# A change to a kernel

A Trainium2 kernel in Tile for eight cores. Each change is traced through the code before it is run; then its result is given, and at the end why.

## The inputs

From the reference program:

~~~python
D_MODEL = 1024
BATCH = 1
SEQ = 512
DEPTH = 2
DEC_BATCH = 1
DEC_SEQ = 256
PAST_LEN = 128
ATT_HEADS = 4
ATT_QK_DIM = 64
ATT_V_DIM = 128
ATT_WIDTH = ATT_HEADS * ATT_V_DIM
LSTM_HEADS = 4
LSTM_QK_DIM = 64
LSTM_V_DIM = 128
LSTM_WIDTH = LSTM_HEADS * LSTM_V_DIM
MIX_WIDTH = ATT_WIDTH + LSTM_WIDTH
N_GATES = 4 * LSTM_HEADS
COL_WIDTHS = (ATT_HEADS * 2 * ATT_QK_DIM,
              ATT_HEADS * 2 * ATT_QK_DIM,
              ATT_WIDTH,
              LSTM_HEADS * LSTM_QK_DIM,
              LSTM_HEADS * LSTM_QK_DIM,
              LSTM_WIDTH,
              LSTM_WIDTH,
              N_GATES)
IN_WIDTH = 512 + 512 + 512 + 256 + 256 + 512 + 512 + 16
V_COLS = ((1024, 1536), (2048, 2560))
D_FF = 2816
CONV_WIDTH = 3
Q_BLOCK = 128
CHUNK = 128
ALPHA = (2 * DEPTH) ** 0.25
BETA = (8 * DEPTH) ** -0.25
EPS = 1e-5
kernel_name = "hybrid_diffattn_mlstm_encoder"
_drawn_inputs = setup_float32
def setup_float32(seed: int = 0) -> dict:
    key = jax.random.key(0)
    ks = jax.random.split(key, 20)
    f32 = jnp.float32
    nrm = lambda k, shape: jax.random.normal(k, shape, f32)
    col = jnp.arange(IN_WIDTH)
    v_mask = ((col >= V_COLS[0][0]) & (col < V_COLS[0][1])) | ((col >= V_COLS[1][0]) & (col < V_COLS[1][1]))
    col_scale = jnp.where(v_mask, BETA, 1.0).astype(f32)
    w_in = nrm(ks[2], (DEPTH, D_MODEL, IN_WIDTH)) * (D_MODEL ** -0.5) * col_scale
    f_off = jnp.linspace(3.0, 6.0, LSTM_HEADS, dtype=f32)
    zero_h = jnp.zeros((LSTM_HEADS,), f32)
    gate_off = jnp.concatenate([zero_h, f_off, zero_h, f_off])
    gate_bias = gate_off + 0.1 * nrm(ks[3], (DEPTH, N_GATES))
    return {
        "x_prompt": nrm(ks[0], (BATCH, SEQ, D_MODEL)),
        "x_sample": nrm(ks[1], (DEC_BATCH, DEC_SEQ, D_MODEL)),
        "w_in": w_in,
        "gate_bias": gate_bias,
        "lam_q1": 0.1 * nrm(ks[4], (DEPTH, ATT_QK_DIM)),
        "lam_k1": 0.1 * nrm(ks[5], (DEPTH, ATT_QK_DIM)),
        "lam_q2": 0.1 * nrm(ks[6], (DEPTH, ATT_QK_DIM)),
        "lam_k2": 0.1 * nrm(ks[7], (DEPTH, ATT_QK_DIM)),
        "att_norm_g": 1.0 + 0.02 * nrm(ks[8], (DEPTH, ATT_WIDTH)),
        "lstm_norm_g": 1.0 + 0.02 * nrm(ks[9], (DEPTH, LSTM_WIDTH)),
        "w_out": nrm(ks[10], (DEPTH, MIX_WIDTH, D_MODEL)) * (MIX_WIDTH ** -0.5) * BETA,
        "ln1_g": 1.0 + 0.02 * nrm(ks[11], (DEPTH, D_MODEL)),
        "ln1_b": 0.02 * nrm(ks[12], (DEPTH, D_MODEL)),
        "w_gu": nrm(ks[13], (DEPTH, D_MODEL, 2 * D_FF)) * (D_MODEL ** -0.5) * BETA,
        "conv_w": nrm(ks[14], (DEPTH, CONV_WIDTH, D_FF)) * (CONV_WIDTH ** -0.5),
        "conv_b": 0.02 * nrm(ks[15], (DEPTH, D_FF)),
        "w_down": nrm(ks[16], (DEPTH, D_FF, D_MODEL)) * (D_FF ** -0.5) * BETA,
        "ln2_g": 1.0 + 0.02 * nrm(ks[17], (DEPTH, D_MODEL)),
        "ln2_b": 0.02 * nrm(ks[18], (DEPTH, D_MODEL)),
    }
def setup_float32(seed=0):
    import zlib
    import numpy as np
    out = dict(_drawn_inputs(seed))
    spreads = {}
    factors = {'lam_q1': 4.501,
     'lam_q2': 2.992,
     'lam_k2': 2.793,
     'att_norm_g': 8.0,
     'lstm_norm_g': 8.0,
     'conv_b': 8.0}
    for name, (base, spread) in spreads.items():
        noise = np.random.default_rng([zlib.crc32(name.encode()), seed]).standard_normal(out[name].shape)
        drawn = base * np.exp(spread * noise) if base else spread * noise
        out[name] = __import__('jax').numpy.asarray(drawn.astype(out[name].dtype))
    for name, factor in factors.items():
        out[name] = (out[name] * factor).astype(out[name].dtype)
    return out
def setup_inputs():
    return {k: jnp.asarray(v).astype(jnp.bfloat16) for k, v in setup_float32(0).items()}
~~~

## The kernel

This version passes the check below. Parts that the changes do not touch are left out, as marked.

~~~python
import math
import numpy as np
import concourse.bass as bass
from concourse import mybir
BF = mybir.dt.bfloat16
F32 = mybir.dt.float32
I32 = mybir.dt.int32
ACT = mybir.ActivationFunctionType
OP = mybir.AluOpType
AX = mybir.AxisListType
NCORES = 8
GROUPS = [list(range(NCORES))]
D = 1024
KD = 8
DEPTH = 2
FFC = 352
ALPHA = (2 * DEPTH) ** 0.25
EPS = 1e-5
NEG = -1.0e30
SEQS = {"A": 512, "B": 256}
FBLK = ((0, 128), (128, 128), (256, 96))
TOEP = 896
NSC = 48
def input_shard_spec():
    c8 = ("core_a", "core_b", "hbm")
    return {
        "conv_w": (None, None, c8),
        "conv_b": (None, c8),
    }
# ... lines 30 to 53 left out
def kernel(tc, ins, outs):
# ... lines 55 to 63 left out
    with ExitStack() as es:
        cst = es.enter_context(tc.sbuf_pool(name="cst", bufs=1))
        wp = es.enter_context(tc.sbuf_pool(name="wp", bufs=1))
        wd = es.enter_context(tc.sbuf_pool(name="wd", bufs=1))
        xp = es.enter_context(tc.sbuf_pool(name="xp", bufs=1))
        sp = es.enter_context(tc.sbuf_pool(name="sp", bufs=2))
        pp = es.enter_context(tc.psum_pool(name="pp", bufs=3))
        loads = []
        gate = dict(on=None)
        def load(out, in_, eng=None, chain=True, depth=4):
            ins_ = (eng or nc.sync).dma_start(out=out, in_=in_)
            if gate["on"] is not None:
                tc.add_manual_dep(
                    ins_.ins,
                    gate["on"].ins.name,
                    mybir.DependencyInfo(mybir.DependencyClass.Sync, mybir.DependencyReason.DATA),
                    reason="load after",
                )
                gate["on"] = None
            if chain:
                if len(loads) >= depth:
                    tc.add_manual_dep(
                        ins_.ins,
                        loads[-depth].ins.name,
                        mybir.DependencyInfo(mybir.DependencyClass.Sync, mybir.DependencyReason.DATA),
                        reason="pace the loads",
                    )
                loads.append(ins_)
            return ins_
        xin = {"A": ins["x_prompt"][0], "B": ins["x_sample"][0]}
        wt = {0: {}, 1: {}}
        def load_in(l, chain=True, between=None):
            w = ins["w_in"][l].rearrange("(k p) f -> p k f", p=128)
            wq = wp.tile([128, KD, 128], BF, name="wq")
            wk = wp.tile([128, KD, 128], BF, name="wk")
            wv = wp.tile([128, KD, 258], BF, name="wv")
            wg = wp.tile([128, KD, 16], BF, name="wg")
            load(wg[:], w[:, :, 3072:3088], chain=chain)
            if between:
                between()
            load(wv[:, :, 128:256], w[:, :, bass.ds(2048 + hid * 128, 128)], chain=chain)
            load(wv[:, :, 0:128], w[:, :, bass.ds(1024 + hid * 128, 128)], chain=chain)
            load(wk[:, :, 0:64], w[:, :, bass.ds(512 + pid * 64, 64)], chain=chain)
            load(wk[:, :, 64:128], w[:, :, bass.ds(1792 + hid * 64, 64)], chain=chain)
            load(wq[:, :, 0:64], w[:, :, bass.ds(pid * 64, 64)], chain=chain)
            load(wq[:, :, 64:128], w[:, :, bass.ds(1536 + hid * 64, 64)], chain=chain)
            wt[l].update(wq=wq, wk=wk, wv=wv, wg=wg)
        def load_lo(l):
            lo = wp.tile([128, KD, 512], BF, name="wlo")
            src = ins["w_in"][l].rearrange("(k p) f -> p k f", p=128)[:, :, 2560:3072]
            for q in range(2):
                load(lo[:, 4 * q : 4 * q + 4, :], src[:, 4 * q : 4 * q + 4, :])
            wt[l]["wlo"] = lo
        def load_out(l):
            wo = wp.tile([128, KD, D], BF, name="wo", tag="wo")
            src = ins["w_out"][l].rearrange("(k p) f -> p k f", p=128)
            for q in range(4):
                load(wo[:, 2 * q : 2 * q + 2, :], src[:, 2 * q : 2 * q + 2, :])
            wt[l]["wo"] = wo
        def load_gu(l):
            gu = wp.tile([128, KD, 2 * FFC], BF, name="wgu")
            src = ins["w_gu"][l].rearrange("(k p) f -> p k f", p=128)
            for q in range(2):
                load(gu[:, 4 * q : 4 * q + 4, 0:FFC], src[:, 4 * q : 4 * q + 4, bass.ds(pid * FFC, FFC)])
                load(gu[:, 4 * q : 4 * q + 4, FFC:], src[:, 4 * q : 4 * q + 4, bass.ds(2816 + pid * FFC, FFC)])
            wt[l]["wgu"] = gu
        def load_down(l):
            wdn = wd.tile([128, NCORES, 3, D], BF, name="wdn", tag="wdn")
            for r in range(NCORES):
                rows = ins["w_down"][l][r * FFC : (r + 1) * FFC]
                load(wdn[:, r, 0:2, :], rows[0:256].rearrange("(b p) f -> p b f", p=128))
                load(wdn[0:96, r, 2, :], rows[256:352])
            wt[l]["wdn"] = wdn
        window = dict(kind=None, ops=[], load=None)
        sets = {ACT.Exp: "natural_log_exp_and_others", ACT.Ln: "natural_log_exp_and_others", ACT.Gelu: "gelu_and_others"}
        def after(ins_, prev):
            tc.add_manual_dep(
                ins_.ins,
                prev.ins.name,
                mybir.DependencyInfo(mybir.DependencyClass.NoSync, mybir.DependencyReason.DATA),
                reason="activation table order",
            )
        def activation(out, in_, func, **kw):
            kind = sets[func]
            if window["kind"] != kind:
                ld = nc.scalar.preload_act_table_set(kind)
                for o in window["ops"]:
                    after(ld, o)
                window.update(kind=kind, ops=[], load=ld)
            ins_ = nc.scalar.activation(out, in_, func, **kw)
            after(ins_, window["load"])
            window["ops"].append(ins_)
            return ins_
        ident = cst.tile([128, 128], F32, name="ident")
        load(ident[:], ident_t[:, :], chain=False)
        xall = wd.tile([128, 6, D], BF, name="xall", tag="wdn")
        xnat = {"A": xall[:, 0:4], "B": xall[:, 4:6]}
        for b in range(2):
            load(xall[:, 4 + b], xin["B"][b * 128 : b * 128 + 128], eng=nc.scalar, chain=False)
        small = cst.tile([128, NSC], F32, name="small")
        gbias = cst.tile([128, 32], BF, name="gbias")
        def load_small():
            load(small[:], small_t[bass.ds(pid * 128, 128), :], chain=False)
            load(gbias[:], ins["gate_bias"].rearrange("l d -> (l d)").partition_broadcast(128), chain=False)
        load_in(0, chain=False, between=load_small)
        for b in range(4):
            load(xall[:, b], xin["A"][b * 128 : b * 128 + 128], chain=False)
        big = cst.tile([128, 2 * TOEP], F32, name="big")
        load(big[:], big_t[bass.ds(pid * 128, 128), :], chain=False)
        alibi = big[:, 0:TOEP]
        cmask = big[:, TOEP:]
        lamv = sp.tile([128, 4, 128], BF, name="lamv", tag="hgAt", bufs=1)
        for i, nm in enumerate(("lam_q1", "lam_k1", "lam_q2", "lam_k2")):
            load(lamv[:, i, :], ins[nm].rearrange("l d -> (l d)").partition_broadcast(128), chain=False)
        vec = sp.tile([12, D], BF, name="vec", tag="foB", bufs=1)
        nc.gpsimd.memset(vec[:], 0.0)
        for i, nm in enumerate(("ln1_g", "ln1_b", "ln2_g", "ln2_b")):
            load(vec[2 * i : 2 * i + 2, :], ins[nm][:, :], chain=False)
        load(vec[8:10, 0:512], ins["att_norm_g"][:, :], chain=False)
        load(vec[10:12, 0:512], ins["lstm_norm_g"][:, :], chain=False)
        cvec = cst.tile([8, FFC], BF, name="cvec")
        load(cvec[0:6, :], ins["conv_w"].rearrange("l j f -> (l j) f"), chain=False)
        load(cvec[6:8, :], ins["conv_b"][:, :], chain=False)
        load_lo(0)
        load_out(0)
        load_gu(0)
        identb = cst.tile([128, 128], BF, name="identb")
        nc.vector.tensor_copy(identb[:], ident[:])
        onesb_mean = cst.tile([128, 128], BF, name="onesb_mean")
        nc.vector.memset(onesb_mean[:], 1.0 / D)
        onesb_am = cst.tile([128, 128], BF, name="onesb_am")
        nc.vector.memset(onesb_am[:], -ALPHA / D)
        epst = cst.tile([128, 1], F32, name="epst")
        nc.vector.memset(epst[:], EPS)
        onesb_hd = cst.tile([128, 128], BF, name="onesb_hd")
        nc.vector.memset(onesb_hd[:], 1.0 / 128)
        onesb = cst.tile([128, 128], BF, name="onesb")
        nc.vector.memset(onesb[:], 1.0)
        ones6 = cst.tile([6, 128], F32, name="ones6")
        nc.vector.memset(ones6[:], 1.0)
        ones1 = cst.tile([128, 1], BF, name="ones1")
        nc.vector.memset(ones1[:], 1.0)
        alpha_id = cst.tile([128, 2, 128], BF, name="alpha_id")
        alpha_hi = float(np.float32(np.round(ALPHA * 128) / 128))
        nc.vector.tensor_scalar(out=alpha_id[:, 0, :], in0=ident[:], scalar1=alpha_hi, scalar2=None, op0=OP.mult)
        nc.vector.tensor_scalar(out=alpha_id[:, 1, :], in0=ident[:], scalar1=ALPHA - alpha_hi, scalar2=None, op0=OP.mult)
        fsend = {}
        for s in ("B", "A"):
            fsend[s] = cst.tile([128, NCORES, 3, SEQS[s] // NCORES], BF, name=f"fsend{s}")
            nc.gpsimd.memset(fsend[s][96:128, :, 2, :], 0.0)
        dsc = small[:, 0:1]
        dinv = small[:, 1:2]
        evy = {}
        xb = {}
        def x_transpose(s):
            evy[s] = sp.tile([128, KD, SEQS[s]], BF, name=f"evy{s}", bufs=1)
            for b in range(SEQS[s] // 128):
                tps = pp.tile([128, KD, 128], BF, name="tps", tag="mm")
                for k in range(KD):
                    nc.tensor.transpose(tps[:, k, :], xnat[s][:, b, k * 128 : (k + 1) * 128], identb[:])
                half = KD // 2
                nc.vector.tensor_copy(evy[s][:, 0:half, b * 128 : b * 128 + 128], tps[:, 0:half, :])
                nc.scalar.copy(evy[s][:, half:, b * 128 : b * 128 + 128], tps[:, half:, :])
                yield
            tl = SEQS[s] // NCORES
            xb[s] = sp.tile([128, KD, tl], BF, name=f"xb{s}")
            nc.gpsimd.tensor_copy(xb[s][:], evy[s][:, :, bass.ds(pidg * tl, tl)])
            yield
        gb = cst.tile([128, 2, 2], F32, name="gb")
        def gate_bias_cols():
            gtmp = cst.tile([128, 16], F32, name="gtmp")
            for l in range(DEPTH):
                for q in range(2):
                    nc.vector.tensor_tensor(
                        out=gtmp[:], in0=gbias[:, l * 16 : l * 16 + 16], in1=small[:, 2 + 16 * q : 18 + 16 * q], op=OP.mult
                    )
                    nc.vector.tensor_reduce(out=gb[:, l, q : q + 1], in_=gtmp[:], axis=AX.X, op=OP.add)
        vecT = cst.tile([128, KD, 12], F32, name="vecT")
        vecB = cst.tile([128, KD, 12], BF, name="vecB")
        convT = cst.tile([128, 3, 8], F32, name="convT")
        coef = cst.tile([128, 2], F32, name="coef")
        gain = cst.tile([128, 2, 2, 4], F32, name="gain")
        def lambdas():
            lprod = sp.tile([128, 2, 128], F32, name="lprod", tag="tf", bufs=4)
            nc.vector.tensor_tensor(out=lprod[:], in0=lamv[:, 0:4:2, :], in1=lamv[:, 1:4:2, :], op=OP.mult)
            lsum = cst.tile([128, 2, 2], F32, name="lsum")
            nc.vector.tensor_reduce(
                out=lsum[:], in_=lprod[:].rearrange("p a (l d) -> p a l d", l=2), axis=AX.X, op=OP.add
            )
            lexp = cst.tile([128, 2, 2], F32, name="lexp")
            activation(lexp[:], lsum[:], ACT.Exp)
            lam = cst.tile([128, 2], F32, name="lam")
            nc.vector.tensor_tensor(out=lam[:], in0=lexp[:, 0, :], in1=lexp[:, 1, :], op=OP.subtract)
            for l in range(DEPTH):
                li = 0.8 - 0.6 * math.exp(-0.3 * l)
                nc.vector.tensor_scalar(
                    out=coef[:, l : l + 1], in0=lam[:, l : l + 1], scalar1=li, scalar2=-1.0, op0=OP.add, op1=OP.mult
                )
                nc.vector.scalar_tensor_tensor(
                    out=coef[:, l : l + 1], in0=coef[:, l : l + 1], scalar=dsc, in1=dinv, op0=OP.mult, op1=OP.add
                )
        def channel_vectors():
            vps = pp.tile([128, KD, 12], BF, name="vps", tag="tp", bufs=1)
            for k in range(KD):
                nc.tensor.transpose(vps[:, k, :], vec[0:12, k * 128 : (k + 1) * 128], identb[0:12, 0:12])
            nc.vector.tensor_copy(vecT[:], vps[:])
            nc.vector.tensor_copy(vecB[:], vps[:])
            cps = pp.tile([128, 3, 8], BF, name="cps", tag="tp", bufs=1)
            for i, (o, n) in enumerate(FBLK):
                nc.tensor.transpose(cps[0:n, i, :], cvec[0:8, o : o + n], identb[0:8, 0:8])
            nc.vector.memset(convT[:], 0.0)
            nc.vector.tensor_copy(convT[:, 0:2, :], cps[:, 0:2, :])
            nc.vector.tensor_copy(convT[0:96, 2, :], cps[0:96, 2, :])
            for l in range(DEPTH):
                li = 0.8 - 0.6 * math.exp(-0.3 * l)
                nc.vector.tensor_scalar(
                    out=gain[:, l, 0, :], in0=vecT[:, 0:4, 8 + l], scalar1=1.0 - li, scalar2=None, op0=OP.mult
                )
                nc.vector.tensor_copy(gain[:, l, 1, :], vecT[:, 0:4, 10 + l])
        def gate_weights(l):
            w = wt[l]
            for q in range(2):
                t = sp.tile([128, KD, 16], F32, name="gwt", bufs=1)
                gw = nc.vector.tensor_tensor(
                    out=t[:],
                    in0=w["wg"][:],
                    in1=small[:, 2 + 16 * q : 18 + 16 * q].unsqueeze(1).to_broadcast([128, KD, 16]),
                    op=OP.mult,
                )
                if l:
                    after(gw, mark["fsend", l - 1, "A"])
                r = sp.tile([128, KD], F32, name="gwr", bufs=1)
                nc.vector.tensor_reduce(out=r[:], in_=t[:], axis=AX.X, op=OP.add)
                nc.vector.tensor_copy(w["wv"][:, :, 256 + q], r[:])
        state = {"A": {}, "B": {}}
        mark = {}
        def project(l, s):
            n = SEQS[s]
            nb = n // 128
            w = wt[l]
            ev = evy[s]
            G = sp.tile([128, 2, nb], F32, name=f"G{s}", bufs=1)
            v = sp.tile([128, nb, 256], BF, name=f"v{s}", bufs=1)
            state[s].update(v=v, G=G)
            for b in range(nb):
                ps = pp.tile([128, 512], F32, name=f"pv{s}", tag="mm")
                for k in range(KD):
                    mm = nc.tensor.matmul(
                        ps[:, 0:258], ev[:, k, b * 128 : b * 128 + 128], w["wv"][:, k, :], start=k == 0, stop=k == KD - 1
                    )
                    mark.setdefault(("in", l, s), mm)
                nc.scalar.copy(v[:, b, :], ps[:, 0:256])
                nc.vector.tensor_tensor(out=G[:, :, b], in0=ps[:, 256:258], in1=gb[:, l, :], op=OP.add)
                yield
            kT = sp.tile([128, n], BF, name=f"kT{s}", bufs=1)
            qT = sp.tile([128, n], BF, name=f"qT{s}", bufs=1)
            state[s].update(kT=kT, qT=qT)
            for dst, nm in ((kT, "wk"), (qT, "wq")):
                ps = pp.tile([128, 512], F32, name=f"p{nm}{s}", tag="mm")
                for k in range(KD):
                    nc.tensor.matmul(ps[:, 0:n], w[nm][:, k, :], ev[:, k, :], start=k == 0, stop=k == KD - 1)
                if nm == "wk":
                    nc.vector.tensor_copy(dst[:], ps[:, 0:n])
                else:
                    nc.scalar.mul(dst[:], ps[:, 0:n], 0.125)
                yield
        def gates(s):
            n = SEQS[s] // 128
            G = state[s]["G"]
            ab = sp.tile([128, n], F32, name=f"g_ab{s}", bufs=1)
            nc.scalar.activation(ab[:], G[:, 1, :], ACT.Abs)
            ex = sp.tile([128, n], F32, name=f"g_ex{s}", bufs=1)
            activation(ex[:], ab[:], ACT.Exp, scale=-1.0)
            ln = sp.tile([128, n], F32, name=f"g_ln{s}", bufs=1)
            activation(ln[:], ex[:], ACT.Ln, bias=1.0)
            lf = sp.tile([128, n], F32, name=f"g_lf{s}", bufs=1)
            nc.vector.scalar_tensor_tensor(out=lf[:], in0=G[:, 1, :], scalar=0.0, in1=ln[:], op0=OP.min, op1=OP.subtract)
            tp = pp.tile([n, 2, 128], F32, name=f"g_tp{s}", tag="sm", bufs=2)
# ... lines 342 to 344 left out
            row = sp.tile([n, 2, 128], F32, name=f"g_row{s}", bufs=1)
# ... lines 346 to 348 left out
            bf_ = sp.tile([n, 128], F32, name=f"g_bf{s}", bufs=1)
            nc.vector.tensor_tensor_scan(out=bf_[:], data0=ones6[0:n, :], data1=lfr, initial=0.0, op0=OP.mult, op1=OP.add)
            tot = bf_[:, 127:128]
            pre = pp.tile([n, 2], F32, name=f"g_pre{s}", tag="sm", bufs=2)
            nc.tensor.matmul(pre[:, 0:1], small[0:n, 34 : 34 + n], tot, start=True, stop=True)
            t1 = sp.tile([n, 128], F32, name=f"g_t1{s}", bufs=1)
# ... lines 355 to 357 left out
            B = sp.tile([n, 128], F32, name=f"g_B{s}", bufs=1)
            nc.vector.scalar_tensor_tensor(out=B[:], in0=bf_[:], scalar=pre[:, 0:1], in1=t1[:], op0=OP.add, op1=OP.add)
            u = sp.tile([n, 128], F32, name=f"g_u{s}", bufs=1)
            nc.vector.tensor_tensor(out=u[:], in0=igr, in1=B[:], op=OP.subtract)
            cf = sp.tile([n, 128], F32, name=f"g_cf{s}", bufs=1)
            nc.vector.tensor_tensor_scan(out=cf[:], data0=u[:], data1=u[:], initial=NEG, op0=OP.max, op1=OP.max)
            cb = sp.tile([n, 128], F32, name=f"g_cb{s}", bufs=1)
# ... lines 365 to 368 left out
            dg = sp.tile([n, n], F32, name=f"g_dg{s}", bufs=1)
            nc.vector.tensor_scalar(out=dg[:], in0=ident[0:n, 0:n], scalar1=cf[:, 127:128], scalar2=None, op0=OP.mult)
            bm = pp.tile([n, n], F32, name=f"g_bm{s}", tag="sm", bufs=2)
            nc.tensor.matmul(bm[:], ones6[0:n, 0:n], dg[:], start=True, stop=True)
            bmm = sp.tile([n, n], F32, name=f"g_bmm{s}", bufs=1)
            nc.vector.tensor_tensor(out=bmm[:], in0=bm[:], in1=small[0:n, 40 : 40 + n], op=OP.add)
            cpre = sp.tile([n, 1], F32, name=f"g_cpre{s}", bufs=1)
            nc.vector.tensor_reduce(out=cpre[:], in_=bmm[:], axis=AX.X, op=OP.max)
            yield
            df = sp.tile([n, 128], F32, name=f"g_df{s}", bufs=1)
            nc.vector.tensor_tensor(out=df[:], in0=cb[:], in1=cf[:], op=OP.subtract)
            nc.vector.scalar_tensor_tensor(out=df[:], in0=df[:], scalar=small[0:n, 0:1], in1=cf[:], op0=OP.mult, op1=OP.add)
            nc.vector.tensor_scalar(out=df[:], in0=df[:], scalar1=cpre[:], scalar2=-1.0, op0=OP.max, op1=OP.mult)
            rr = sp.tile([n, 2, 128], F32, name=f"g_rr{s}", bufs=1)
            nc.vector.tensor_tensor(out=rr[:, 0, :], in0=df[:], in1=B[:], op=OP.min)
            nc.vector.tensor_tensor(out=rr[:, 1, :], in0=rr[:, 0, :], in1=B[:], op=OP.subtract)
            yield
            up = pp.tile([128, 2, n], F32, name=f"g_up{s}", tag="sm", bufs=2)
            nc.tensor.matmul(up[:, 0, :], u[:], ident[0:n, 0:n], start=True, stop=True)
            nc.tensor.matmul(up[:, 1, :], rr[:, 1, :], ident[0:n, 0:n], start=True, stop=True)
            ucol = sp.tile([128, n], F32, name=f"g_ucol{s}", bufs=1)
            nc.vector.tensor_copy(ucol[:], up[:, 0, :])
            ecol = sp.tile([128, n], F32, name=f"g_ecol{s}", bufs=1)
            activation(ecol[:], up[:, 1, :], ACT.Exp)
            state[s].update(ucol=ucol, ecol=ecol, rr=rr)
            yield
        def mixers(l, s):
            n = SEQS[s]
            nb = n // 128
            tl = n // NCORES
            st = state[s]
            rr = st["rr"]
            send = sp.tile([128, NCORES, 2, tl], BF, name=f"msend{s}", bufs=1)
            rb = pp.tile([128, 512], F32, name="rb", tag="sc", bufs=2)
# ... lines 403 to 406 left out
            rbs = sp.tile([128, 512], F32, name="m_rbs", tag="mt", bufs=5)
            nc.scalar.copy(rbs[:, 0:n], rb[:, 0:n])
            mt = []
            for sb in range(nb):
                t = sp.tile([128, 512], F32, name="m_t", tag="mt", bufs=5)
# ... lines 412 to 414 left out
            pT = sp.tile([128, nb, n], BF, name=f"pT{s}", tag=f"pT{s}", bufs=1)
            sq = sp.tile([128, nb, n], BF, name=f"sq{s}", tag=f"sq{s}", bufs=1)
            pend = []
            def tail(qb, p, sm, pe, ps2):
                rc = sp.tile([128, 1], F32, name="a_rc")
                nc.vector.reciprocal(rc[:], sm[:])
                nc.vector.tensor_scalar(
                    out=p[:, 0:n], in0=p[:, 0:n], scalar1=rc[:], scalar2=coef[:, l : l + 1], op0=OP.mult, op1=OP.mult
                )
                tp = pp.tile([128, 4, 128], BF, name="a_tp", tag="tp", bufs=1)
                for kb in range(nb):
                    nc.tensor.transpose(tp[:, kb, :], p[:, kb * 128 : kb * 128 + 128], identb[:])
                nc.vector.tensor_tensor(out=sq[:, qb, :], in0=ps2[:, 0:n], in1=pe[:, 0:n], op=OP.mult)
                eng = nc.scalar.copy if qb % 2 == 0 else nc.vector.tensor_copy
                eng(pT[:, :, qb * 128 : qb * 128 + 128], tp[:, 0:nb, :])
            for qb in range(nb):
                o = 384 - 128 * qb
                blk = slice(qb * 128, qb * 128 + 128)
                ps = pp.tile([128, 512], F32, name="sc", tag="sc", bufs=2)
                nc.tensor.matmul(ps[:, 0:n], st["qT"][0:64, blk], st["kT"][0:64, :], start=True, stop=True)
                nt = sp.tile([128, 512], F32, name="a_nt", tag="tf", bufs=4)
                mx = sp.tile([128, 1], F32, name="a_mx")
# ... lines 437 to 440 left out
                p = sp.tile([128, 512], BF, name="a_p", bufs=2)
                sm = sp.tile([128, 1], F32, name="a_sm")
                activation(p[:, 0:n], nt[:, 0:n], ACT.Exp, scale=-1.0, bias=mx[:], accum_out=sm[:])
                pe = sp.tile([128, 512], F32, name="m_pe", tag="tf", bufs=4)
# ... lines 445 to 447 left out
                ps2 = pp.tile([128, 512], F32, name="kq", tag="sc", bufs=2)
# ... lines 449 to 453 left out
            den = pp.tile([128, 4], F32, name="den", tag="sm", bufs=2)
# ... lines 455 to 459 left out
            dd = sp.tile([128, 4], F32, name="m_dd")
            nc.scalar.activation(dd[:, 0:nb], den[:, 0:nb], ACT.Abs)
            num = pp.tile([128, 4, 128], F32, name="num", tag="mm")
# ... lines 463 to 469 left out
            hn = sp.tile([128, 4, 128], BF, name="m_hn", bufs=1)
            nc.vector.tensor_tensor(
                out=hn[:, 0:nb, :], in0=num[:, 0:nb, :], in1=dd[:, 0:nb].unsqueeze(2).to_broadcast([128, nb, 128]), op=OP.mult
            )
            ops = pp.tile([128, 512], F32, name="ops", tag="mm")
            for kb in range(nb):
                nc.tensor.matmul(ops[:, 0:n], st["v"][:, kb, 0:128], pT[:, kb, :], start=kb == 0, stop=kb == nb - 1)
            nc.scalar.copy(send[:, :, 0, :], ops[:, 0:n].rearrange("p (r t) -> p r t", t=tl))
            tp = pp.tile([128, 4, 128], BF, name="m_tp", tag="tp", bufs=1)
            for jb in range(nb):
                nc.tensor.transpose(tp[:, jb, :], hn[:, jb, :], identb[:])
            nc.vector.tensor_copy(send[:, :, 1, :], tp[:, 0:nb, :].rearrange("p b (r t) -> p (b r) t", t=tl))
            st["send"] = send
            yield
        def alltoall(dst, src):
            with tc.collective(replica_groups=GROUPS, shared_outs=[dst], sems=1) as cc:
                (recv,) = cc.sems
                inc = cc.remote_dma_broadcast_einops(dst, src, remote_sem=recv, rearrange="R p S f -> S p R f")
                cc.wait_inc(recv, inc, acquire=[dst], expected_ns=2000)
        def allgather(dst, src, pattern="R p f -> S p R f"):
            with tc.collective(replica_groups=GROUPS, shared_outs=[dst], sems=1) as cc:
                (recv,) = cc.sems
                inc = cc.remote_dma_broadcast_einops(dst, src, remote_sem=recv, repeat=pattern)
                cc.wait_inc(recv, inc, acquire=[dst], expected_ns=3000)
        def mix_exchange(s):
            tl = SEQS[s] // NCORES
            got = sp.tile([128, NCORES, 2, tl], BF, name=f"mgot{s}", bufs=1)
            alltoall(got[:].rearrange("p r a t -> p r (a t)"), state[s]["send"][:].rearrange("p r a t -> p r (a t)"))
            state[s]["got"] = got
        def ogate(l, s):
            tl = SEQS[s] // NCORES
            ps = pp.tile([128, 4, tl], F32, name="ogp", tag="mm")
            for h in range(4):
                for k in range(KD):
                    nc.tensor.matmul(
                        ps[:, h, :], wt[l]["wlo"][:, k, h * 128 : h * 128 + 128], xb[s][:, k, :], start=k == 0, stop=k == KD - 1
                    )
            e = sp.tile([128, 4, tl], F32, name=f"oe{s}", bufs=1)
            nc.vector.tensor_scalar(out=e[:], in0=ps[:], scalar1=-80.0, scalar2=None, op0=OP.max)
            activation(e[:], e[:], ACT.Exp, scale=-1.0)
            activation(e[:], e[:], ACT.Ln, bias=1.0)
            activation(e[:], e[:], ACT.Exp, scale=-1.0)
            gg = sp.tile([128, 4, tl], F32, name=f"gg{s}", bufs=1)
            nc.vector.tensor_tensor(
                out=gg[:], in0=e[:], in1=gain[:, l, 1, :].unsqueeze(2).to_broadcast([128, 4, tl]), op=OP.mult
            )
            state[s]["gg"] = gg
        def rsqrt(out, v):
            activation(v, v, ACT.Ln, bias=epst[:])
            activation(out, v, ACT.Exp, scale=-0.5)
        def residual(s):
            tl = SEQS[s] // NCORES
            mp = pp.tile([128, 2, 64], F32, name=f"xm{s}", tag="sm", bufs=2)
            for k in range(KD):
                nc.tensor.matmul(mp[:, 0, 0:tl], onesb_am[:], xb[s][:, k, :], start=k == 0, stop=k == KD - 1)
            nm = sp.tile([128, tl], BF, name=f"nm{s}", bufs=1)
            nc.vector.tensor_copy(nm[:], mp[:, 0, 0:tl])
            yp = pp.tile([128, KD, tl], F32, name="yp", tag="mm")
            state[s].update(yp=yp, nm=nm)
            residual_half(s, 0)
        def residual_half(s, h):
            tl = SEQS[s] // NCORES
            yp = state[s]["yp"]
            sl = slice(4 * h, 4 * h + 4)
            flat = yp[:, sl, :].rearrange("p k t -> p (k t)")
            xflat = xb[s][:, sl, :].rearrange("p k t -> p (k t)")
            nc.tensor.matmul(flat, alpha_id[:, 0, :], xflat, start=True, stop=False)
            nc.tensor.matmul(flat, alpha_id[:, 1, :], xflat, start=False, stop=False)
            nc.tensor.matmul(
                yp[:, sl, :], identb[:], state[s]["nm"][:].unsqueeze(1).to_broadcast([128, 4, tl]), start=False, stop=False
            )
        def half_done(s, h):
            st = state[s]
            tl = SEQS[s] // NCORES
            if h == 0:
                st["zb"] = sp.tile([128, KD, tl], BF, name=f"zb{s}", tag=f"w1{s}", bufs=1)
                st["zq"] = sp.tile([128, KD, tl], BF, name=f"zq{s}", tag=f"w2{s}", bufs=1)
            sl = slice(4 * h, 4 * h + 4)
            nc.scalar.activation(st["zq"][:, sl, :], st["yp"][:, sl, :], ACT.Square)
            nc.vector.tensor_copy(st["zb"][:, sl, :], st["yp"][:, sl, :])
        def layer_norm(l, which, s):
            tl = SEQS[s] // NCORES
            shp = [128, KD, tl]
            gi = (0 if which == 1 else 4) + l
            t = state[s]
            mp = pp.tile([128, 2, 64], F32, name=f"lnst{s}", tag="sm", bufs=2)
            for i, src in ((0, "zb"), (1, "zq")):
                for k in range(KD):
                    nc.tensor.matmul(mp[:, i, 0:tl], onesb_mean[:], t[src][:, k, :], start=k == 0, stop=k == KD - 1)
            mu = sp.tile([128, tl], BF, name=f"ln_mu{s}", bufs=1)
            nc.vector.tensor_copy(mu[:], mp[:, 0, 0:tl])
            m2 = sp.tile([128, tl], F32, name=f"ln_m2{s}", bufs=1)
            nc.vector.tensor_tensor(out=m2[:], in0=mu[:], in1=mu[:], op=OP.mult)
            va = sp.tile([128, tl], F32, name=f"ln_va{s}", bufs=1)
            nc.vector.tensor_tensor(out=va[:], in0=mp[:, 1, 0:tl], in1=m2[:], op=OP.subtract)
            nc.vector.tensor_scalar(out=va[:], in0=va[:], scalar1=0.0, scalar2=None, op0=OP.max)
            rs = sp.tile([128, tl], BF, name=f"ln_rs{s}", bufs=1)
            rsqrt(rs[:], va[:])
            zc = sp.tile(shp, BF, name=f"ln_zc{s}", tag=f"hg{s}t", bufs=1)
            nc.vector.tensor_tensor(out=zc[:], in0=t["zb"][:], in1=mu[:].unsqueeze(1).to_broadcast(shp), op=OP.subtract)
            zn = sp.tile(shp, BF, name=f"ln_zn{s}", tag=f"w3{s}", bufs=1)
            nc.vector.tensor_tensor(
                out=zn[:], in0=zc[:], in1=vecB[:, :, gi].unsqueeze(2).to_broadcast(shp), op=OP.mult
            )
            nc.vector.tensor_tensor(out=zc[:], in0=zn[:], in1=rs[:].unsqueeze(1).to_broadcast(shp), op=OP.mult)
            xo = sp.tile(shp, BF, name=f"xb{s}")
            nc.vector.tensor_tensor(
                out=xo[:], in0=zc[:], in1=vecB[:, :, gi + 2].unsqueeze(2).to_broadcast(shp), op=OP.add
            )
            xb[s] = xo
        def gather_x(s):
            ev = sp.tile([128, KD, SEQS[s]], BF, name=f"evy{s}", bufs=1)
            allgather(ev[:], xb[s][:], "R p k t -> S p k (R t)")
            evy[s] = ev
        def out_proj(l, s):
            tl = SEQS[s] // NCORES
            got = state[s]["got"]
            residual(s)
            yield
            gv = got[:].rearrange("p (h j) a t -> p h j (a t)", j=2)
            x = sp.tile([128, 4, 2 * tl], BF, name=f"hx{s}", tag=f"w1{s}", bufs=1)
            nc.vector.tensor_tensor(out=x[:], in0=gv[:, :, 0, :], in1=gv[:, :, 1, :], op=OP.add)
            sq = sp.tile([128, 4, 2 * tl], BF, name=f"hsq{s}", tag=f"w2{s}", bufs=1)
            nc.scalar.activation(sq[:], x[:], ACT.Square)
            nq = 8 * tl // 128
            ms = pp.tile([128, 4], F32, name="ms", tag="sm", bufs=2)
            sqf = sq[:].rearrange("p h t -> p (h t)")
            for q in range(nq):
                nc.tensor.matmul(ms[:, q : q + 1], sqf[:, q * 128 : q * 128 + 128], onesb_hd[:, 0:1], start=True, stop=True)
            xg = sp.tile([128, 4, 2 * tl], F32, name=f"hg{s}", tag=f"hg{s}t", bufs=1)
            nc.vector.tensor_tensor(
                out=xg[:, :, 0:tl], in0=x[:, :, 0:tl], in1=gain[:, l, 0, :].unsqueeze(2).to_broadcast([128, 4, tl]), op=OP.mult
            )
            rc = sp.tile([128, nq], F32, name=f"hrc{s}", bufs=1)
            activation(rc[:], ms[:, 0:nq], ACT.Ln, bias=epst[:])
            activation(rc[:], rc[:], ACT.Exp, scale=-0.5)
            r = pp.tile([128, 512], F32, name="hr", tag="mm")
            for q in range(nq):
                dg = sp.tile([128, 128], BF, name="h_dg", bufs=3)
                nc.vector.tensor_scalar(out=dg[:], in0=identb[:], scalar1=rc[:, q : q + 1], scalar2=None, op0=OP.mult)
                nc.tensor.matmul(r[:, q * 128 : q * 128 + 128], onesb[:], dg[:], start=True, stop=True)
            nc.vector.tensor_tensor(out=xg[:, :, tl:], in0=x[:, :, tl:], in1=state[s]["gg"][:], op=OP.mult)
            mx = sp.tile([128, 2, 4, tl], BF, name=f"mix{s}", tag=f"w3{s}", bufs=1)
            nc.vector.tensor_tensor(
                out=mx[:].rearrange("p a h t -> p h a t"),
                in0=xg[:].rearrange("p h (a t) -> p h a t", a=2),
                in1=r[:, 0 : 8 * tl].rearrange("p (h a t) -> p h a t", h=4, a=2),
                op=OP.mult,
            )
            yield
            yp = state[s]["yp"]
            mv = mx[:].rearrange("p a h t -> p (a h) t")
            for dk in range(KD):
                for k in range(KD):
                    nc.tensor.matmul(
                        yp[:, dk, :], wt[l]["wo"][:, k, dk * 128 : dk * 128 + 128], mv[:, k, :], start=False, stop=k == KD - 1 and dk % 4 == 3
                    )
                if dk % 4 == 3:
                    half_done(s, dk // 4)
                    if dk == 3:
                        residual_half(s, 1)
            yield
            layer_norm(l, 1, s)
            yield
        def ffn_up(l, s):
            n = SEQS[s]
            tl = n // NCORES
            ev = evy[s]
            w = wt[l]["wgu"]
            send = fsend[s]
            for i, (o, m) in enumerate(FBLK):
                gp = pp.tile([128, 512], F32, name="gp", tag="mm")
                for k in range(KD):
                    mm = nc.tensor.matmul(gp[0:m, 0:n], w[:, k, o : o + m], ev[:, k, :], start=k == 0, stop=k == KD - 1)
                    mark.setdefault(("up", l, s), mm)
                c = sp.tile([128, 512], F32, name="f_c", tag="tf", bufs=4)
                nc.scalar.activation(
                    c[0:m, 0:n], gp[0:m, 0:n], ACT.Identity,
                    scale=convT[0:m, i, 3 * l + 1 : 3 * l + 2], bias=convT[0:m, i, 6 + l : 7 + l],
                )
                nc.vector.scalar_tensor_tensor(
                    out=c[0:m, 1:n], in0=gp[0:m, 0 : n - 1], scalar=convT[0:m, i, 3 * l : 3 * l + 1], in1=c[0:m, 1:n],
                    op0=OP.mult, op1=OP.add,
                )
                nc.vector.scalar_tensor_tensor(
                    out=c[0:m, 0 : n - 1], in0=gp[0:m, 1:n], scalar=convT[0:m, i, 3 * l + 2 : 3 * l + 3], in1=c[0:m, 0 : n - 1],
                    op0=OP.mult, op1=OP.add,
                )
                g = sp.tile([128, 512], F32, name="f_g", tag="tf", bufs=4)
                activation(g[0:m, 0:n], c[0:m, 0:n], ACT.Gelu)
                yield
                upp = pp.tile([128, 512], F32, name="upp", tag="mm")
                for k in range(KD):
                    nc.tensor.matmul(
                        upp[0:m, 0:n], w[:, k, FFC + o : FFC + o + m], ev[:, k, :], start=k == 0, stop=k == KD - 1
                    )
                mark["fsend", l, s] = nc.vector.tensor_tensor(
                    out=send[0:m, :, i, :],
                    in0=upp[0:m, 0:n].rearrange("p (r t) -> p r t", t=tl),
                    in1=g[0:m, 0:n].rearrange("p (r t) -> p r t", t=tl),
                    op=OP.mult,
                )
                yield
        def ffn_exchange(s):
            got = sp.tile([128, NCORES, 3, SEQS[s] // NCORES], BF, name=f"fgot{s}", bufs=1)
            alltoall(got[:].rearrange("p r a t -> p r (a t)"), fsend[s][:].rearrange("p r a t -> p r (a t)"))
            state[s]["fgot"] = got
        def ffn_down(l, s):
            got = state[s]["fgot"]
            w = wt[l]["wdn"]
            residual(s)
            yp = state[s]["yp"]
            for dk in range(KD):
                i = 0
                for r in range(NCORES):
                    for b, (o, m) in enumerate(FBLK):
                        mm = nc.tensor.matmul(
                            yp[:, dk, :], w[0:m, r, b, dk * 128 : dk * 128 + 128], got[0:m, r, b, :],
                            start=False, stop=i == 3 * NCORES - 1 and dk % 4 == 3,
                        )
                        mark.setdefault(("down", l, s), mm)
                        i += 1
                if dk % 4 == 3:
                    half_done(s, dk // 4)
                    if dk == 3:
                        residual_half(s, 1)
                    yield
            layer_norm(l, 2, s)
            yield
        def finish(s):
            tl = SEQS[s] // NCORES
            op = pp.tile([64, KD, 128], BF, name="fop", tag="tp", bufs=1)
            for k in range(KD):
                nc.tensor.transpose(op[0:tl, k, :], xb[s][:, k, :], identb[:])
            o = sp.tile([tl, D], BF, name=f"fo{s}", tag="hgAt" if s == "A" else "foB", bufs=1)
            nc.vector.tensor_copy(o[:, 0:512], op[0:tl, 0:4].rearrange("t k d -> t (k d)"))
            nc.scalar.copy(o[:, 512:], op[0:tl, 4:].rearrange("t k d -> t (k d)"))
            pool, tag = (wp, "wo") if s == "B" else (wd, "wdn")
            al = pool.tile([tl, NCORES, D], BF, name=f"fall{s}", tag=tag)
            allgather(al[:], o[:])
            dst = outs[0 if s == "A" else 1][0].rearrange("(r t) d -> t r d", t=tl)
            nc.sync.dma_start(out=dst, in_=al[:])
        def run(g, n=1000):
            for _ in range(n):
                if next(g, "end") == "end":
                    return
        def weave(*plan):
            for g, n in plan:
                run(g, n)
        def chain(*gens):
            for g in gens:
                yield from g
        run(x_transpose("B"))
        gate_bias_cols()
        gate_weights(0)
        pB = project(0, "B")
        run(pB, 2)
        gB = gates("B")
        tA = x_transpose("A")
        weave((gB, 1), (pB, 1), (gB, 1), (pB, 1), (tA, 1), (gB, 1), (tA, 1), (gB, 1), (tA, 1))
        lambdas()
        weave((gB, 100), (tA, 100))
        load_down(0)
        pA = project(0, "A")
        for l in range(DEPTH):
            more = l + 1 < DEPTH
            mB = mixers(l, "B")
            gA = gates("A")
            mA = mixers(l, "A")
            run(pA, 4)
            run(gA, 3)
            run(pA)
            run(gA)
            run(mB)
            mix_exchange("B")
            if l == 0:
                channel_vectors()
            run(mA, 2)
            ogate(l, "B")
            ogate(l, "A")
            run(mA)
            mix_exchange("A")
            oB = out_proj(l, "B")
            oA = out_proj(l, "A")
            run(oB, 3)
            run(oA, 2)
            run(oB)
            gather_x("B")
            run(oA)
            gather_x("A")
            run(ffn_up(l, "B"))
            ffn_exchange("B")
            run(ffn_up(l, "A"))
            ffn_exchange("A")
            if more:
                gate["on"] = mark["up", l, "A"]
                load_in(l + 1)
                load_lo(l + 1)
                load_out(l + 1)
            dB = ffn_down(l, "B")
            dA = ffn_down(l, "A")
            run(dB)
            if more:
                gather_x("B")
            else:
                finish("B")
            run(dA)
            if more:
                gate["on"] = mark["down", l, "A"]
                load_gu(l + 1)
                gather_x("A")
                gate_weights(l + 1)
                run(project(l + 1, "B"))
                run(gates("B"))
                pA = project(l + 1, "A")
                run(pA, 1)
                gate["on"] = mark["in", l + 1, "A"]
                load_down(l + 1)
            else:
                finish("A")
~~~

## The check

Each version is built for the chip and then run in the instruction-level simulator with its race detector on. The run must end, and the outputs must be finite and agree with the reference within bounds. A version can fail by a data race, a semaphore race, a deadlock, NaN or inf, wrong values, a read of memory that it has not written, or a refusal by the build. The simulator fills memory that was never written with NaN and refuses most reads of bytes that still belong to an earlier tile. Tile gives a tile its slot at its first write; tiles of one tag take their slots in the order in which the code first writes them, while other ready work may be reordered; a deadlock over slots is found when the kernel is built. The race detector takes semaphore waits and drains, with what follows from them, as order. Queue order serves between TensorE's matmuls and transposes, except in the row-tile case below; on another engine it does not order a compute instruction's write after an earlier compute instruction's read, whatever the distance. It also counts as data races, when nothing orders them, two engines on one PSUM bank and 32-partition quadrant, reads included; two matmuls from different row tiles of one tiling mode into one bank and quadrant; and two Pool instructions in which different Q7 cores both read or both write the same 16 partitions, the cores being counted from each operand's start partition. A wait on an engine's compute instruction covers its earlier compute instructions. Most reads of SBUF or PSUM bytes last written under another tensor's name are refused, padding included.

## Change 1, to the kernel above

~~~diff
--- before.py
+++ after.py
@@ -158,16 +158,16 @@
         load(ident[:], ident_t[:, :], chain=False)
         xall = wd.tile([128, 6, D], BF, name="xall", tag="wdn")
         xnat = {"A": xall[:, 0:4], "B": xall[:, 4:6]}
-        for b in range(2):
-            load(xall[:, 4 + b], xin["B"][b * 128 : b * 128 + 128], eng=nc.scalar, chain=False)
+        for b in range(4):
+            load(xall[:, b], xin["A"][b * 128 : b * 128 + 128], eng=nc.scalar, chain=False)
         small = cst.tile([128, NSC], F32, name="small")
         gbias = cst.tile([128, 32], BF, name="gbias")
         def load_small():
             load(small[:], small_t[bass.ds(pid * 128, 128), :], chain=False)
             load(gbias[:], ins["gate_bias"].rearrange("l d -> (l d)").partition_broadcast(128), chain=False)
         load_in(0, chain=False, between=load_small)
-        for b in range(4):
-            load(xall[:, b], xin["A"][b * 128 : b * 128 + 128], chain=False)
+        for b in range(2):
+            load(xall[:, 4 + b], xin["B"][b * 128 : b * 128 + 128], chain=False)
         big = cst.tile([128, 2 * TOEP], F32, name="big")
         load(big[:], big_t[bass.ds(pid * 128, 128), :], chain=False)
         alibi = big[:, 0:TOEP]
@@ -481,20 +481,20 @@
             nc.vector.tensor_copy(send[:, :, 1, :], tp[:, 0:nb, :].rearrange("p b (r t) -> p (b r) t", t=tl))
             st["send"] = send
             yield
-        def alltoall(dst, src):
+        def alltoall(dst, src, ns):
             with tc.collective(replica_groups=GROUPS, shared_outs=[dst], sems=1) as cc:
                 (recv,) = cc.sems
                 inc = cc.remote_dma_broadcast_einops(dst, src, remote_sem=recv, rearrange="R p S f -> S p R f")
-                cc.wait_inc(recv, inc, acquire=[dst], expected_ns=2000)
-        def allgather(dst, src, pattern="R p f -> S p R f"):
+                cc.wait_inc(recv, inc, acquire=[dst], expected_ns=ns)
+        def allgather(dst, src, ns, pattern="R p f -> S p R f"):
             with tc.collective(replica_groups=GROUPS, shared_outs=[dst], sems=1) as cc:
                 (recv,) = cc.sems
                 inc = cc.remote_dma_broadcast_einops(dst, src, remote_sem=recv, repeat=pattern)
-                cc.wait_inc(recv, inc, acquire=[dst], expected_ns=3000)
+                cc.wait_inc(recv, inc, acquire=[dst], expected_ns=ns)
         def mix_exchange(s):
             tl = SEQS[s] // NCORES
             got = sp.tile([128, NCORES, 2, tl], BF, name=f"mgot{s}", bufs=1)
-            alltoall(got[:].rearrange("p r a t -> p r (a t)"), state[s]["send"][:].rearrange("p r a t -> p r (a t)"))
+            alltoall(got[:].rearrange("p r a t -> p r (a t)"), state[s]["send"][:].rearrange("p r a t -> p r (a t)"), 1300 if s == "A" else 950)
             state[s]["got"] = got
         def ogate(l, s):
             tl = SEQS[s] // NCORES
@@ -559,7 +559,7 @@
             mu = sp.tile([128, tl], BF, name=f"ln_mu{s}", bufs=1)
             nc.vector.tensor_copy(mu[:], mp[:, 0, 0:tl])
             m2 = sp.tile([128, tl], F32, name=f"ln_m2{s}", bufs=1)
-            nc.vector.tensor_tensor(out=m2[:], in0=mu[:], in1=mu[:], op=OP.mult)
+            nc.scalar.activation(m2[:], mp[:, 0, 0:tl], ACT.Square)
             va = sp.tile([128, tl], F32, name=f"ln_va{s}", bufs=1)
             nc.vector.tensor_tensor(out=va[:], in0=mp[:, 1, 0:tl], in1=m2[:], op=OP.subtract)
             nc.vector.tensor_scalar(out=va[:], in0=va[:], scalar1=0.0, scalar2=None, op0=OP.max)
@@ -579,7 +579,7 @@
             xb[s] = xo
         def gather_x(s):
             ev = sp.tile([128, KD, SEQS[s]], BF, name=f"evy{s}", bufs=1)
-            allgather(ev[:], xb[s][:], "R p k t -> S p k (R t)")
+            allgather(ev[:], xb[s][:], 3500 if s == "A" else 2050, "R p k t -> S p k (R t)")
             evy[s] = ev
         def out_proj(l, s):
             tl = SEQS[s] // NCORES
@@ -672,7 +672,7 @@
                 yield
         def ffn_exchange(s):
             got = sp.tile([128, NCORES, 3, SEQS[s] // NCORES], BF, name=f"fgot{s}", bufs=1)
-            alltoall(got[:].rearrange("p r a t -> p r (a t)"), fsend[s][:].rearrange("p r a t -> p r (a t)"))
+            alltoall(got[:].rearrange("p r a t -> p r (a t)"), fsend[s][:].rearrange("p r a t -> p r (a t)"), 1700 if s == "A" else 1150)
             state[s]["fgot"] = got
         def ffn_down(l, s):
             got = state[s]["fgot"]
@@ -704,9 +704,9 @@
             o = sp.tile([tl, D], BF, name=f"fo{s}", tag="hgAt" if s == "A" else "foB", bufs=1)
             nc.vector.tensor_copy(o[:, 0:512], op[0:tl, 0:4].rearrange("t k d -> t (k d)"))
             nc.scalar.copy(o[:, 512:], op[0:tl, 4:].rearrange("t k d -> t (k d)"))
-            pool, tag = (wp, "wo") if s == "B" else (wd, "wdn")
+            pool, tag = (wp, "wo") if s == "A" else (wd, "wdn")
             al = pool.tile([tl, NCORES, D], BF, name=f"fall{s}", tag=tag)
-            allgather(al[:], o[:])
+            allgather(al[:], o[:], 3500 if s == "A" else 2050)
             dst = outs[0 if s == "A" else 1][0].rearrange("(r t) d -> t r d", t=tl)
             nc.sync.dma_start(out=dst, in_=al[:])
         def run(g, n=1000):
@@ -719,46 +719,30 @@
         def chain(*gens):
             for g in gens:
                 yield from g
-        run(x_transpose("B"))
+        run(x_transpose("A"))
         gate_bias_cols()
         gate_weights(0)
-        pB = project(0, "B")
-        run(pB, 2)
-        gB = gates("B")
-        tA = x_transpose("A")
-        weave((gB, 1), (pB, 1), (gB, 1), (pB, 1), (tA, 1), (gB, 1), (tA, 1), (gB, 1), (tA, 1))
+        run(project(0, "A"))
+        run(gates("A"))
+        run(x_transpose("B"))
+        run(project(0, "B"))
         lambdas()
-        weave((gB, 100), (tA, 100))
+        run(gates("B"))
+        channel_vectors()
         load_down(0)
-        pA = project(0, "A")
         for l in range(DEPTH):
             more = l + 1 < DEPTH
-            mB = mixers(l, "B")
-            gA = gates("A")
-            mA = mixers(l, "A")
-            run(pA, 4)
-            run(gA, 3)
-            run(pA)
-            run(gA)
-            run(mB)
-            mix_exchange("B")
-            if l == 0:
-                channel_vectors()
-            run(mA, 2)
+            run(mixers(l, "A"))
+            mix_exchange("A")
+            ogate(l, "A")
             ogate(l, "B")
-            ogate(l, "A")
-            run(mA)
-            mix_exchange("A")
-            oB = out_proj(l, "B")
             oA = out_proj(l, "A")
-            run(oB, 3)
-            run(oA, 2)
-            run(oB)
-            gather_x("B")
             run(oA)
             gather_x("A")
-            run(ffn_up(l, "B"))
-            ffn_exchange("B")
+            run(mixers(l, "B"))
+            mix_exchange("B")
+            run(out_proj(l, "B"))
+            gather_x("B")
             run(ffn_up(l, "A"))
             ffn_exchange("A")
             if more:
@@ -766,24 +750,24 @@
                 load_in(l + 1)
                 load_lo(l + 1)
                 load_out(l + 1)
-            dB = ffn_down(l, "B")
-            dA = ffn_down(l, "A")
-            run(dB)
+            run(ffn_down(l, "A"))
+            if more:
+                gather_x("A")
+            else:
+                finish("A")
+            run(ffn_up(l, "B"))
+            ffn_exchange("B")
+            run(ffn_down(l, "B"))
             if more:
                 gather_x("B")
+                gate["on"] = mark["down", l, "B"]
+                load_gu(l + 1)
+                gate_weights(l + 1)
+                run(project(l + 1, "A"))
+                run(gates("A"))
+                run(project(l + 1, "B"))
+                run(gates("B"))
+                gate["on"] = mark["in", l + 1, "B"]
+                load_down(l + 1)
             else:
                 finish("B")
-            run(dA)
-            if more:
-                gate["on"] = mark["down", l, "A"]
-                load_gu(l + 1)
-                gather_x("A")
-                gate_weights(l + 1)
-                run(project(l + 1, "B"))
-                run(gates("B"))
-                pA = project(l + 1, "A")
-                run(pA, 1)
-                gate["on"] = mark["in", l + 1, "A"]
-                load_down(l + 1)
-            else:
-                finish("A")
~~~

### Trace

1. The diff, hunk by hunk.
 - Start-up loads: the A blocks of `xall` go on `nc.scalar`; the B blocks move to `nc.sync` after `load_in(0)`. Tile `xall`, tag "wdn".
 - `alltoall` and `allgather` gain a parameter `ns`, passed to `expected_ns`; `mix_exchange` passes it.
 - `layer_norm`: `m2` becomes a ScalarE Square of PSUM `mp[:, 0, 0:tl]`.
 - `gather_x`, `ffn_exchange`: new `ns` arguments.
 - `finish`: `fallA` goes to `wp`/"wo", `fallB` to `wd`/"wdn".
 - Prologue and layer loop: A runs before B, mostly without interleaving; `channel_vectors` moves ahead of the loop; `gate["on"]` uses "down"/"in" of B.

2. Start-up loads. `xall[:, b]` for b = 0..3 and `xall[:, 4 + b]` for b = 0, 1 still cover all six blocks. `xnat["A"] = xall[:, 0:4]` and `xnat["B"] = xall[:, 4:6]` read the same slices as before. Each transpose depends on the DMA of its own block, and Tile makes the waits. The ScalarE queue's DMAs come first, into the first tile of the slot, so nothing holds them.

3. Does every call match the new signatures? The callers are `mix_exchange` (950/1300), `ffn_exchange` (1150/1700), `gather_x` (`ev, xb, ns, pattern`) and `finish` (`al, o, ns`, default pattern). All four pass `ns` third. The wait amount is still `inc`, returned by the send, so no semaphore value changes; `expected_ns` appears nowhere else in the printed code.

4. `m2`. `mp` is one "sm" tile, [128, 2, 64] F32 = 512 bytes, hence one bank. `nc.vector.tensor_copy(mu[:], mp[:, 0, 0:tl])` and `nc.scalar.activation(m2[:], mp[:, 0, 0:tl], ACT.Square)` both read it. Could these reads meet in the bank? The Trainium skill's PSUM page says even two engines' reads on one bank and quadrant collide. Tile, however, serialises any same-bank pair of two engines within a tensor, and both accesses name the same tile. The following `va` on VectorE reads `m2` as well as `mp[:, 1]`, so it has a data wait on ScalarE. The TensorE writer and the next user of the slot are covered by the same tracking and the release.

5. Legality and value of that Square. PSUM input and SBUF F32 output are allowed to ScalarE; all tl columns (64 or 32) are written before `va` reads them. Square is not put in the `sets` dictionary, but `half_done` issues it both after Exp/Ln and after Gelu windows, and the skill says cheap functions appear in every table set, with square listed in the 1-ULP group. Numerically, `m2` is now the square of the fp32 mean instead of the bf16-rounded mean. That makes E[z²] − mean² closer to the true variance, and the clamp at 0 stays.

6. Prologue producers. `x_transpose("A")` needs `identb`, written earlier. `gate_bias_cols` and `gate_weights(0)` write `gb` and `wv[:, :, 256:258]` before `project(0, "A")` reads 258 columns. `gates("A")` uses the `G` from that project. `x_transpose("B")` writes `evyB` and `xbB` before `project(0, "B")`. `lambdas` writes `coef` before any mixer; `channel_vectors` writes `gain`, `vecB`, `convT` before `ogate`, `out_proj` and `ffn_up`. Nothing is read ahead of its writer.

7. Slots in tag "wdn" (bufs=1): `xall`, `wdn` l=0, `wdn` l=1, `fallB`. The readers of `xall` are both transposes, and `load_down(0)` is emitted after both. `load_down(1)` comes after `ffn_down(0, "B")`, the last reader of `wdn` l=0. `fallB` comes after `ffn_down(1, "B")`. No user of the slot is needed by an earlier one's release.

8. Tag "wo": `wo` l=0, `wo` l=1, `fallA`. Is `wo` l=1 still needed when `finish("A")` runs? Its last reader is `out_proj(1, "B")`, emitted before `ffn_up(1, "A")` and so before `finish("A")`. The old placement would have made `fallA` wait for the slot of `wdn`, which `ffn_down(1, "B")` still had to read; the swap avoids that. Size: `fallA` is 8 × 1024 × 2 = 16384 bytes per partition, and `wo` is 8 × 1024 × 2 = 16384, so the slot does not grow.

9. Other shared tags. "hgAt": `lamv` is last read in `lambdas`, then `hgA`, `ln_zcA`, and last `foA`. "foB": `vec` is read by `channel_vectors`, then `foB`. "tf" has four slots and every user is short. `evyA` (bufs=1) at the first `gather_x("A")` replaces the tile read by `project(0, "A")` and the `xb` copy, both already emitted; at the second, by `ffn_up(0, "A")`. `xb` rotates over two slots, the third writer (second norm of layer 0) waiting on the first tile's `ogate` and `residual`, emitted earlier.

10. PSUM. The banks are mm 3 + tp 1 + sc 2 + sm 2 = 8, as before. With no interleaving of the two `out_proj` generators, one `yp` and one `hr` are live at a time, so at most two of three "mm" slots are held across yields. `ogate` A and B release `ogp` at their first VectorE read.

11. Sync queue and gates. In order: `load_in(1)`, gated on the first "up" matmul of (0, A); `load_lo(1)`, after both `ogate`s; `load_out(1)`, after `out_proj(0, "B")`; `load_gu(1)`, gated on ("down", 0, "B"), with `ffn_up(0, "B")` already emitted; `load_down(1)`, gated on ("in", 1, "B"). That last mark needs `wv` of layer 1, loaded earlier on the queue. Each mark exists before use, and each wait points at earlier work. `after(gw, mark["fsend", 0, "A"])` joins two VectorE instructions in emission order.

12. Collectives in layer 0: mix A, gather A, mix B, gather B, ffn A, gather A, ffn B, gather B. Every core emits the same list. `fsend` and `msend` are per sequence; their rewriting in layer 1 follows the exchange that reads them by Tile's tracking. Activation windows are chained in emission order, which is also a data order, so they form no cycle. The omitted lines inside `gates`, `mixers` and `_tables` are not altered and are not guessed at.

13. No fault was found. The riskiest new access is the ScalarE read of `mp` beside VectorE's; Tile's same-bank serialising within the tensor closes it. Next is the placement of `fallA`, closed by `run(out_proj(l, "B"))` standing before `finish("A")`. The forecast is that the version passes.

Verdict before the run: it passes the check (chance of passing: 88 in 100).

### Result

The version passed the check.

## Why change 1 passed

A near version read memory that it had not written, or went out of bounds:

~~~text
concourse.bass_interp.WorkerFailure: Worker process crashed during simulation: 1 (exit code 1), 2 (exit code 1), 3 (exit code 1), 4 (exit code 1), 5 (exit code 1), 6 (exit code 1), 7 (exit code 1), 8 (exit code 1)
Worker 1 raised RuntimeError: Attempt to read data for sbuf tensor gain_199 (id: 37) accessed memory that's uninitialized
(The other workers' errors are in this exception's `raised`, and on stderr.)
~~~

From that version to this one:

~~~diff
--- before.py
+++ after.py
@@ -729,4 +729,5 @@
         lambdas()
         run(gates("B"))
+        channel_vectors()
         load_down(0)
         for l in range(DEPTH):
@@ -736,6 +737,4 @@
             ogate(l, "A")
             ogate(l, "B")
-            if l == 0:
-                channel_vectors()
             oA = out_proj(l, "A")
             run(oA)
~~~

One thing that this reordering could break, and that a near version did break, was the set-up of `gain`. `ogate` reads it with `in1=gain[:, l, 1, :].unsqueeze(2)`. Its printed writers are in `channel_vectors`: `nc.vector.tensor_copy(gain[:, l, 1, :], vecT[:, 0:4, 10 + l])` and the `tensor_scalar` into `gain[:, l, 0, :]`. In the passing version `channel_vectors()` stands after `run(gates("B"))`, ahead of the layer loop, so both `ogate` calls follow the writes.

The near version called `ogate(l, "A")` and `ogate(l, "B")` first and only then `if l == 0: channel_vectors()`. Its message, "sbuf tensor gain_199 ... accessed memory that's uninitialized", names the buffer but not the reader. By the printed code the reader is the multiply in `ogate`: no other printed line reads `gain` before the call.

Two rules decide it. A version fails by a read of memory that it has not written, as the check states, and the message shows the simulator refusing such a read. Tile derives its dependencies from accesses as they are traced, so a write emitted later cannot become the producer of an earlier read. The kernel before change 1 was protected because it called `channel_vectors()` before `ogate(l, "B")`.

The other moved lifetimes hold as well: `fallA` takes the "wo" slot only after `run(out_proj(l, "B"))`, the last reader of layer 1's `wo`.

On a chip. No chip run of this version is shown, and a pass in the simulator leaves that open.

The trace in hindsight. The forecast was right. Step 6 decided it: "`channel_vectors` writes `gain`, `vecB`, `convT` before `ogate`". Step 13 ranked the PSUM read of `mp` and the place of `fallA` as riskiest; the near run shows that the position of `channel_vectors` was a real edge too.

Step 12 is false in "emission order, which is also a data order": `ffn_up(l, "B")` does not depend on the `layer_norm` of `ffn_down(l, "A")` emitted before it. The edges are acyclic because `activation` always points from later emitted instructions to earlier ones.

The pass settles, for the simulator, the shared reads of `mp`, the slot order and the new `expected_ns` values. What lies in the left-out lines of `gates` and `mixers` was not traced.

To carry over. When a change reorders the phases of a Tile kernel, check for each constant built by a helper that the helper's call stands before the first reader in emission order, here `channel_vectors()` before `ogate`.
